# A change to a kernel

A Trainium2 kernel in Tile. Each change is traced through the code before it is run; then its result is given, and at the end why.

## The inputs

From the reference program:

~~~python
D_MODEL = 2048
BATCH = 1
SEQ = 512
DEPTH = 1
CTX_LEN = 256
GRID_W = 64
D_MIX = D_MODEL
W_CONV = D_MIX // 2
W_LRU = D_MIX - W_CONV
N_CONV_GROUPS = 16
N_LRU_HEADS = 16
LRU_HEAD_DIM = W_LRU // N_LRU_HEADS
CONV_A_WIDTH = 3
CONV_A_LEFT = 1
CONV_B_WIDTH = 4
CONV_B_LEFT = 2
LRU_C = 8.0
N_DIR = 2
D_IN_PROJ = 4 * W_CONV + 2 * W_LRU
EPS = 1e-6
kernel_name = "hybrid_conv_rglru_parallel_heads_dit"
_drawn_inputs = setup_inputs
def setup_inputs(seed: int = 0) -> dict:
    key = jax.random.key(seed)
    ks = jax.random.split(key, 20)
    f = jnp.float32
    nrm = lambda k, s, sc: jax.random.normal(k, s, f) * sc
    a0 = jax.random.uniform(ks[17], (DEPTH, N_DIR, W_LRU), f, 0.9, 0.999)
    s = a0 ** (1.0 / LRU_C)
    lru_lambda = jnp.log(s) - jnp.log1p(-s)
    return {
        "x": nrm(ks[0], (BATCH, SEQ, D_MODEL), 1.0),
        "c": nrm(ks[1], (BATCH, D_MODEL), 1.0),
        "ctx": nrm(ks[2], (BATCH, CTX_LEN, D_MODEL), 1.0),
        "c_ctx": nrm(ks[3], (D_MODEL,), 1.0),
        "norm_g": 1.0 + nrm(ks[4], (DEPTH, D_MODEL), 0.02),
        "w_ada": nrm(ks[5], (DEPTH, D_MODEL, 3 * D_MODEL), 0.5 * D_MODEL ** -0.5),
        "b_ada": nrm(ks[6], (DEPTH, 3 * D_MODEL), 0.02),
        "w_in": nrm(ks[7], (DEPTH, D_MODEL, D_IN_PROJ), D_MODEL ** -0.5),
        "w_conv_a": nrm(ks[8], (DEPTH, CONV_A_WIDTH, W_CONV), CONV_A_WIDTH ** -0.5),
        "w_conv_b": nrm(ks[9], (DEPTH, CONV_B_WIDTH, W_LRU), CONV_B_WIDTH ** -0.5),
        "b_conv_b": nrm(ks[10], (DEPTH, W_LRU), 0.02),
        "lru_wa": nrm(ks[11], (DEPTH, N_DIR, N_LRU_HEADS, LRU_HEAD_DIM, LRU_HEAD_DIM), LRU_HEAD_DIM ** -0.5),
        "lru_ba": nrm(ks[12], (DEPTH, N_DIR, W_LRU), 0.02),
        "lru_wx": nrm(ks[13], (DEPTH, N_DIR, N_LRU_HEADS, LRU_HEAD_DIM, LRU_HEAD_DIM), LRU_HEAD_DIM ** -0.5),
        "lru_bx": nrm(ks[14], (DEPTH, N_DIR, W_LRU), 0.02),
        "lru_lambda": lru_lambda,
        "w_out": nrm(ks[15], (DEPTH, D_MIX, D_MODEL), D_MIX ** -0.5),
        "final_g": 1.0 + nrm(ks[16], (D_MODEL,), 0.02),
    }
def setup_inputs(seed=0):
    import zlib
    import numpy as np
    out = dict(_drawn_inputs(seed))
    spreads = {}
    factors = {'norm_g': 5.216,
     'lru_ba': 200.0,
     'lru_bx': 200.0,
     'final_g': 22.976,
     'ctx': 48.584,
     'c_ctx': 64.0,
     'b_conv_b': 64.0,
     'lru_lambda': 24.328,
     'w_conv_b': 7.345,
     'lru_wa': 8.0,
     'lru_wx': 8.0}
    for name, (base, spread) in spreads.items():
        noise = np.random.default_rng([zlib.crc32(name.encode()), seed]).standard_normal(out[name].shape)
        drawn = base * np.exp(spread * noise) if base else spread * noise
        out[name] = __import__('jax').numpy.asarray(drawn.astype(out[name].dtype))
    for name, factor in factors.items():
        out[name] = (out[name] * factor).astype(out[name].dtype)
    return out
~~~

## The kernel

This version passes the check below.

~~~python
from contextlib import ExitStack
import concourse.bass as bass
import concourse.tile as tile
from concourse import mybir
from concourse._compat import with_exitstack
F32 = mybir.dt.float32
F32R = mybir.dt.float32r
AF = mybir.ActivationFunctionType
ALU = mybir.AluOpType
AX = mybir.AxisListType
PSUM = bass.MemoryType.PSUM
D = 2048
KT = D // 128
T = 512
TC = 256
TA = T + TC
NM = 8
GRID_W = 64
EPS = 1e-6
LRU_C = 8.0
PCOLS = [("ng", 16), ("bsc", 16), ("bsh", 16), ("c", 16), ("cc", 16), ("wca", 24), ("wcb", 32),
         ("bcb", 8), ("gb", 32), ("lam", 16)]
POFF = {}
_o = 0
for _n, _w in PCOLS:
    POFF[_n] = (_o, _w)
    _o += _w
NP = _o
A_TILES = [("c", 0), ("u", 0), ("b", 0), ("g", 0), ("c", 1), ("u", 1), ("b", 1)]
_REST = [("g", 1)] + [(n, m) for m in range(2, NM) for n in "cubg"]
N_FIRST = 3
BC_TILES = (_REST[:N_FIRST] + [("v", m) for m in range(NM)] + _REST[N_FIRST:]
            + [("q", m) for m in range(NM)])
NA = len(A_TILES)
W_OFF = {"b": 0, "c": 8, "u": 16, "g": 24, "v": 32, "q": 40}
N_BC = 2 * len(BC_TILES)
N_D = 32
N_GT = 32
NHC = 3
@with_exitstack
def tile_hybrid_layer(ctx, tc, xt, ct, xn, wada, wgt, bgt, wa_, wbc, wout, lruw, par, ident, fg, out):
    nc = tc.nc
    const = ctx.enter_context(tc.tile_pool(name="const", bufs=1))
    stage = ctx.enter_context(tc.tile_pool(name="stage", bufs=3))
    p_lat = tc.tile_pool(name="lat", bufs=16, side="right")
    p_ctx = tc.tile_pool(name="ctxp", bufs=16, side="right")
    s_lat, s_ctx = ExitStack(), ExitStack()
    hl = s_lat.enter_context(p_lat)
    hc = s_ctx.enter_context(p_ctx)
    ctx.enter_context(tc.manual_schedule())
    s_a = ExitStack()
    ta = s_a.enter_context(tc.tile_pool(name="ta", bufs=2))
    pa = ctx.enter_context(tc.tile_pool(name="pa", bufs=6, space=PSUM))
    def raw_tile():
        return stage.tile([128, 1024], F32, name="raw", bufs=5)
    def split(raw, n=1024):
        hi = stage.tile([128, 1024], F32R, name="whi", bufs=3)
        lo = stage.tile([128, 1024], F32R, name="wlo", bufs=3)
        nc.scalar.copy(hi[:, :n], raw[:, :n])
        nc.vector.tensor_tensor(lo[:, :n], raw[:, :n], hi[:, :n].bitcast(F32), op=ALU.subtract)
        return hi, lo
    def mm3(acc, wh, wl, h, n, first, last, **kw):
        nc.tensor.matmul(acc, wh, h[0][:, :n], start=first, stop=False, **kw)
        nc.tensor.matmul(acc, wh, h[1][:, :n], start=False, stop=False, **kw)
        nc.tensor.matmul(acc, wl, h[0][:, :n], start=False, stop=last, **kw)
    pt = const.tile([128, NP], F32, name="pt")
    nc.sync.dma_start(pt, par)
    idt = const.tile([128, 128], F32, name="idt")
    nc.sync.dma_start(idt, ident)
    def pc(name, i=0, n=1):
        o, w = POFF[name]
        return pt[:, o + i:o + i + n]
    xl, xc = [], []
    for k in range(KT):
        t = hl.tile([128, T], F32, name="xhi", bufs=17)
        nc.sync.dma_start(t, xt[k])
        xl.append(t)
    rawa, rawq = {}, {}
    def load_ada(g, p):
        t = ta.tile([128, 4, 256], F32, name="rada", bufs=8)
        nc.sync.dma_start(t.rearrange("p a b -> p (a b)"), wada[g, p])
        rawa[g, p] = t
    def load_wa(k):
        t = raw_tile()
        nc.sync.dma_start(t[:, :NA * 128], wa_[k])
        rawq["a", k] = t
    def load_xc(k):
        t = hc.tile([128, TC], F32, name="xchi", bufs=16 + NHC)
        nc.sync.dma_start(t, ct[k])
        xc.append(t)
    ones32 = const.tile([128, 32], F32, name="ones32")
    nc.vector.memset(ones32, 1.0)
    ones = const.tile([128, 128], F32, name="ones")
    nc.vector.memset(ones, 1.0)
    cmean = const.tile([128, 4], F32, name="cmean")
    nc.vector.memset(cmean[:, 0:2], 1.0 / (32 * D))
    nc.vector.memset(cmean[:, 2:4], 1.0 / D)
    cs = const.tile([128, KT, 32], F32, name="cs")
    nc.vector.memset(cs, 0.0)
    sg0 = const.tile([128, 32], F32, name="sg0")
    o_c = POFF["c"][0]
    nc.scalar.activation(sg0, pt[:, o_c:o_c + 32], AF.Sigmoid)
    for v in range(2):
        nc.vector.tensor_tensor(cs[:, :, v], pc("c", 0, 16) if v == 0 else pc("cc", 0, 16),
                                sg0[:, 16 * v:16 * v + 16], op=ALU.mult)
    bsc1 = const.tile([128, KT], F32, name="bsc1")
    nc.vector.tensor_scalar(bsc1, pc("bsc", 0, KT), 1.0, None, op0=ALU.add)
    lam = pc("lam", 0, 16)
    sp8 = const.tile([128, 16], F32, name="sp8")
    nsp8 = const.tile([128, 16], F32, name="nsp8")
    w0 = const.tile([128, 16], F32, name="w0")
    w1 = const.tile([128, 16], F32, name="w1")
    w2 = const.tile([128, 16], F32, name="w2")
    def softplus():
        nc.scalar.activation(w0, lam, AF.Abs)
        nc.scalar.activation(w0, w0, AF.Exp, scale=-1.0)
        nc.vector.tensor_scalar(w1, w0, 2.0, None, op0=ALU.add)
        nc.vector.reciprocal(w2, w1)
        nc.vector.tensor_tensor(w0, w0, w2, op=ALU.mult)
        nc.vector.tensor_tensor(w1, w0, w0, op=ALU.mult)
        nc.vector.tensor_scalar(w2, w1, 1.0 / 17, 1.0 / 15, op0=ALU.mult, op1=ALU.add)
        for j in range(13, 0, -2):
            nc.vector.tensor_tensor(w2, w2, w1, op=ALU.mult)
            nc.vector.tensor_scalar(w2, w2, 1.0 / j, None, op0=ALU.add)
        nc.vector.tensor_tensor(w2, w2, w0, op=ALU.mult)
        nc.vector.tensor_scalar(w0, lam, -1.0, 0.0, op0=ALU.mult, op1=ALU.max)
        nc.vector.scalar_tensor_tensor(w0, w2, 2.0, w0, op0=ALU.mult, op1=ALU.add)
        nc.vector.tensor_scalar(sp8, w0, LRU_C, None, op0=ALU.mult)
        nc.vector.tensor_scalar(nsp8, w0, -LRU_C, None, op0=ALU.mult)
    softplus()
    aux = pa.tile([128, 512], F32, name="bacc")
    acc = [pa.tile([128, 512], F32, name="bacc") for i in range(NA - 2)]
    accp = pa.tile([128, 2, 512], F32, name="plru", bufs=1)
    acc += [accp[:, 0, :], accp[:, 1, :]]
    cq = {}
    def rsqrt_cols(pool, ms, n, nm):
        s = pool.tile([128, n], F32, name="rq_s" + nm)
        r = pool.tile([128, n], F32, name="rq_r" + nm)
        u = pool.tile([128, n], F32, name="rq_u" + nm)
        nc.scalar.activation(s, ms, AF.Sqrt)
        nc.vector.reciprocal(r, s)
        nc.vector.tensor_tensor(u, r, r, op=ALU.mult)
        nc.vector.tensor_tensor(u, u, ms, op=ALU.mult)
        nc.vector.tensor_scalar(u, u, -0.5, 1.5, op0=ALU.mult, op1=ALU.add)
        nc.vector.tensor_tensor(r, r, u, op=ALU.mult)
        return r
    wsp = {}
    gq = [None]
    def split_a(k):
        wsp["a", k] = split(rawq.pop(("a", k)), NA * 128)
    for p in range(4):
        load_ada(0, p)
    load_wa(0)
    for p in range(4):
        load_ada(1, p)
    load_wa(1)
    gs = const.tile([128, KT, 2], F32, name="gs")
    sh = const.tile([128, KT, 2], F32, name="sh")
    hlat, hctx = [None] * KT, [None] * KT
    def ada(g, p):
        for j in range(4):
            nc.tensor.matmul(aux[32 * j:32 * j + 32, 0:256], cs[:, 4 * p + j, :], rawa[g, p][:, j, :],
                             start=p == 0, stop=p == 3, skip_group_check=True)
        if p == 3:
            st = ta.tile([128, 256], F32, name="sada")
            nc.scalar.copy(st, aux[:, 0:256])
            rawa["s", g] = st
    for k in range(KT):
        sq = ta.tile([128, T], F32, name="sq", bufs=4)
        nc.scalar.activation(sq, xl[k], AF.Square)
        j = k % 4
        nc.tensor.matmul(acc[6][32 * j:32 * j + 32, :], ones32, sq, start=k < 4, stop=k >= KT - 4,
                         skip_group_check=True)
    ssum = ta.tile([128, T], F32, name="sq", bufs=4)
    nc.vector.tensor_copy(ssum, acc[6])
    for j in range(4):
        nc.tensor.matmul(acc[5][:, 2 * j:2 * j + 2], ssum[:, 128 * j:128 * j + 128], cmean[:, 0:2],
                         start=True, stop=True, skip_group_check=True)
    ms = ta.tile([128, 4], F32, name="ms")
    nc.vector.tensor_scalar(ms, acc[5][:, 0:8:2], EPS, None, op0=ALU.add)
    rl = rsqrt_cols(ta, ms, 4, "l")
    ada(0, 0)
    for j in range(4):
        nc.tensor.transpose(acc[4][:, 128 * j:128 * j + 128], rl[:, j:j + 1].to_broadcast([128, 128]), idt)
    rinvB = ta.tile([128, T], F32, name="rinvB", bufs=1)
    nc.scalar.copy(rinvB, acc[4])
    for p in range(1, 4):
        ada(0, p)
    def ada_t(g):
        st = rawa["s", g]
        for h in range(2):
            nc.tensor.transpose(aux[:, 256 + 128 * h:384 + 128 * h], st[:, 128 * h:128 * h + 128], idt)
        m = ta.tile([128, 2, 2], F32, name="mods")
        v = aux[:, 256:512].rearrange("p (s q v) -> p s v q", s=2, q=4)[:, :, 0:2, :]
        nc.vector.tensor_reduce(m, v, axis=AX.X, op=ALU.add)
        nc.vector.tensor_scalar(gs[:, g, :], m[:, 0, :], bsc1[:, g:g + 1], pc("ng", g), op0=ALU.add, op1=ALU.mult)
        nc.vector.tensor_scalar(sh[:, g, :], m[:, 1, :], pc("bsh", g), None, op0=ALU.add)
    def make_h(k, v, x, rb, n, hi, lo):
        nc.vector.scalar_tensor_tensor(x, x, gs[:, k, v:v + 1], rb, op0=ALU.mult, op1=ALU.mult)
        nc.scalar.activation(hi, x, AF.Identity, bias=sh[:, k, v:v + 1])
        nc.vector.scalar_tensor_tensor(lo, x, sh[:, k, v:v + 1], hi.bitcast(F32), op0=ALU.add,
                                       op1=ALU.subtract)
    def h_lat(k):
        hi = hl.tile([128, T], F32R, name="xhi", bufs=17)
        lo = hl.tile([128, T], F32R, name="hlo")
        make_h(k, 0, xl[k], rinvB, T, hi, lo)
        hlat[k] = (hi, lo)
    def h_ctx(ks):
        for k in ks:
            nc.vector.scalar_tensor_tensor(xc[k], xc[k], gs[:, k, 1:2], cq["b"], op0=ALU.mult, op1=ALU.mult)
        for k in ks:
            hctx[k] = (hc.tile([128, TC], F32R, name="xchi", bufs=16 + NHC), hc.tile([128, TC], F32R, name="hclo"))
            nc.scalar.activation(hctx[k][0], xc[k], AF.Identity, bias=sh[:, k, 1:2])
        for k in ks:
            nc.vector.scalar_tensor_tensor(hctx[k][1], xc[k], sh[:, k, 1:2], hctx[k][0].bitcast(F32),
                                           op0=ALU.add, op1=ALU.subtract)
    def ctx_sq(k):
        t = ta.tile([128, TC], F32, name="sqc", bufs=4) if k else const.tile([128, TC], F32, name="sqc0")
        nc.scalar.activation(t, xc[k], AF.Square)
        if k == 0:
            cq["s"] = t
        else:
            nc.gpsimd.tensor_tensor(cq["s"], cq["s"], t, op=ALU.add)
    def ctx_stat():
        ps = pa.tile([128, 512], F32, name="bacc")
        for j in range(2):
            nc.tensor.matmul(ps[:, 2 * j:2 * j + 2], cq["s"][:, 128 * j:128 * j + 128], cmean[:, 2:4],
                             start=True, stop=True, skip_group_check=True)
        m2 = tq[0].tile([128, 2], F32, name="msc")
        nc.vector.tensor_scalar(m2, ps[:, 0:4:2], EPS, None, op0=ALU.add)
        cq["r"] = rsqrt_cols(tq[0], m2, 2, "c")
    def ctx_stat2():
        ps = pa.tile([128, 512], F32, name="bacc")
        for j in range(2):
            nc.tensor.transpose(ps[:, 128 * j:128 * j + 128], cq["r"][:, j:j + 1].to_broadcast([128, 128]), idt)
        cq["b"] = tq[0].tile([128, TC], F32, name="rinvC")
        nc.scalar.copy(cq["b"], ps[:, :TC])
    def main_a(k, j):
        hi, lo = wsp["a", k]
        s = slice(128 * j, 128 * j + 128)
        mm3(acc[j], hi[:, s], lo[:, s], hlat[k], T, k == 0, k == KT - 1)
    def piece_src(s):
        if s < N_BC:
            return wbc[s]
        return wout[s - N_BC]
    NS = N_BC + N_D
    def load_piece(s):
        t = raw_tile()
        nc.sync.dma_start(t, piece_src(s))
        rawq[s] = t
    def split_piece(s):
        raw = rawq.pop(s)
        if s >= N_BC:
            c = (s - N_BC) // 8
            r3 = raw.rearrange("p (k n) -> p k n", k=2)
            g = gq[0][:, None, 512 * c:512 * c + 512].to_broadcast([128, 2, 512])
            nc.vector.tensor_tensor(r3, r3, g, op=ALU.mult)
        wsp[s] = split(raw)
    ada_t(0)
    h_lat(0)
    split_a(0)
    ada(1, 0)
    ada(1, 1)
    for k in range(KT):
        if k + 2 < KT:
            for p in range(4):
                load_ada(k + 2, p)
            load_wa(k + 2)
        else:
            load_piece(k + 2 - KT)
            for kk in range(8 * (k - 14), 8 * (k - 14) + 8):
                load_xc(kk)
        main_a(k, 0)
        if k + 1 < KT:
            split_a(k + 1)
            ada(k + 1, 2)
            ada(k + 1, 3)
        else:
            split_piece(0)
        main_a(k, 1)
        if k + 1 < KT:
            ada_t(k + 1)
            h_lat(k + 1)
        for j in range(2, 6):
            main_a(k, j)
        if k + 2 < KT:
            ada(k + 2, 0)
            ada(k + 2, 1)
        main_a(k, 6)
    for kk in range(KT):
        ctx_sq(kk)
    split_piece(1)
    s_a.close()
    yp = ctx.enter_context(tc.tile_pool(name="yp", bufs=8, reuse_waits="tile"))
    gp = ctx.enter_context(tc.tile_pool(name="gp", bufs=1, reuse_waits="tile"))
    s_c = ExitStack()
    tq = [s_c.enter_context(tc.tile_pool(name="tcx", bufs=1, reuse_waits="tile"))]
    s_l = ExitStack()
    lp = [None]
    gacc = gp.tile([128, D], F32, name="gacc")
    nc.gpsimd.memset(gacc, 0.0)
    nc.sync.dma_start(gacc[0:1, :], bgt)
    yA = [None] * NM
    xb = [None] * NM
    cur = {}
    def rows(ap):
        return ap.rearrange("p (r w) -> p r w", w=GRID_W)
    def ev_c(m, ps):
        cur["c"] = tq[0].tile([128, T], F32, name="ctile")
        nc.scalar.copy(cur["c"], ps)
    def ev_u(m, ps):
        cu = tq[0].tile([128, T], F32, name="cutile")
        nc.vector.tensor_tensor(cu, cur["c"], ps, op=ALU.mult)
        y = yp.tile([128, T], F32, name="yA")
        yA[m] = y
        w = lambda j: pc("wca", 3 * m + j)
        yr, cr = rows(y), rows(cu)
        nc.vector.tensor_scalar(y, cu, w(1), None, op0=ALU.mult)
        nc.vector.scalar_tensor_tensor(yr[:, :, 1:], cr[:, :, :-1], w(0), yr[:, :, 1:], op0=ALU.mult, op1=ALU.add)
        nc.vector.scalar_tensor_tensor(yr[:, :, :-1], cr[:, :, 1:], w(2), yr[:, :, :-1], op0=ALU.mult, op1=ALU.add)
    def ev_b(m, ps):
        nc.vector.tensor_tensor(yA[m], yA[m], ps, op=ALU.mult)
    def gate(y, ps):
        sgt = tq[0].tile([128, T], F32, name="sgt", bufs=1)
        nc.scalar.activation(sgt, ps, AF.Sigmoid)
        nc.vector.tensor_tensor(sgt, sgt, ps, op=ALU.mult)
        nc.vector.tensor_tensor(y, y, sgt, op=ALU.mult)
    def ev_g(m, ps):
        gate(yA[m], ps)
    def ev_q(m, ps):
        gate(xb[m][:, :T], ps)
    def conv_b(o, x, m):
        w = lambda j: pc("wcb", 4 * m + j)
        nc.vector.tensor_scalar(o, x, w(2), pc("bcb", m), op0=ALU.mult, op1=ALU.add)
        for j, (so, si) in ((1, (slice(1, None), slice(None, -1))), (0, (slice(2, None), slice(None, -2))),
                            (3, (slice(None, -1), slice(1, None)))):
            nc.vector.scalar_tensor_tensor(o[:, :, so], x[:, :, si], w(j), o[:, :, so], op0=ALU.mult, op1=ALU.add)
    def ev_v(m, ps, psc):
        t = yp.tile([128, TA], F32, name="xb")
        xb[m] = t
        conv_b(rows(t[:, :T]), rows(ps), m)
        conv_b(t[:, None, T:], psc[:, None, :TC], m)
    EV = {"c": ev_c, "u": ev_u, "b": ev_b, "g": ev_g, "q": ev_q, "v": ev_v}
    lwq = {}
    def lw_load(m):
        t = lp[0].tile([128, 512], F32, name="lwr")
        nc.sync.dma_start(t, lruw[m])
        lwq[m] = t
    lru = {}
    def l_prep(m):
        raw = lwq.pop(m)
        hi = lp[0].tile([128, 512], F32R, name="lwh")
        lo = lp[0].tile([128, 512], F32R, name="lwl")
        nc.scalar.copy(hi, raw)
        nc.vector.tensor_tensor(lo, raw, hi.bitcast(F32), op=ALU.subtract)
        xs = []
        for h in range(2):
            a, b = slice(64 * h, 64 * h + 64), slice(64 - 64 * h, 128 - 64 * h)
            t = lp[0].tile([128, TA], F32R, name=f"xs{h}")
            nc.scalar.copy(t[a], xb[m][a])
            nc.vector.tensor_tensor(t[b], xb[m][a], t[a].bitcast(F32), op=ALU.subtract)
            xs.append(t)
        lru.update(w=(hi, lo), xs=xs)
    def l_gate(m, d, h):
        hi, lo = lru["w"]
        x = lru["xs"][h]
        if h == 0:
            lru["r", d] = lp[0].tile([128, TA], F32, name="lr", bufs=2)
            lru["i", d] = lp[0].tile([128, TA], F32, name="li", bufs=2)
        ps = pa.tile([128, 2, 512], F32, name="plru", bufs=1)
        pf = ps.rearrange("p a b -> p (a b)")
        s = slice(128 * (2 * d + h), 128 * (2 * d + h) + 128)
        nc.tensor.matmul(pf[:, 0:T], hi[:, s], x[:, 0:T], start=True, stop=False)
        nc.tensor.matmul(pf[:, T:TA], hi[:, s], x[:, T:TA], start=True, stop=False)
        nc.tensor.matmul(pf[:, 0:T], lo[:, s], x[:, 0:T], start=False, stop=True)
        nc.tensor.matmul(pf[:, T:TA], lo[:, s], x[:, T:TA], start=False, stop=True)
        b = pc("gb", 4 * m + 2 * d + h)
        o = slice(64 * h, 64 * h + 64)
        nc.scalar.activation(lru["r", d][o], pf[0:64, :TA], AF.Sigmoid, bias=b[0:64])
        nc.scalar.activation(lru["i", d][o], pf[64:128, :TA], AF.Sigmoid, bias=b[64:128])
    def l_ix(m, d):
        nc.gpsimd.tensor_tensor(lru["i", d], lru["i", d], xb[m], op=ALU.mult)
    def l_exp(m):
        for d in range(2):
            lru["t", d] = lp[0].tile([128, TA], F32, name="lt", bufs=2)
            nc.scalar.activation(lru["t", d], lru["r", d], AF.Tanh, scale=sp8[:, 2 * m + d:2 * m + d + 1])
        for d in range(2):
            nc.scalar.activation(lru["r", d], lru["r", d], AF.Exp, scale=nsp8[:, 2 * m + d:2 * m + d + 1])
    def l_mul(m):
        for d in range(2):
            x = lp[0].tile([128, TA], F32, name="lx")
            nc.gpsimd.tensor_tensor(x, lru["r", d], lru["r", d], op=ALU.mult)
            nc.vector.scalar_tensor_tensor(lru["t", d], x, 1.0, lru["t", d], op0=ALU.add, op1=ALU.mult)
    def l_sqrt(m):
        for d in range(2):
            nc.scalar.activation(lru["t", d], lru["t", d], AF.Sqrt)
    def l_scan(m):
        for d in range(2):
            a, b, i = lru["r", d], lru["t", d], lru["i", d]
            nc.vector.tensor_tensor(b, b, i, op=ALU.mult)
            if d == 0:
                nc.vector.tensor_tensor_scan(i[:, T:TA], a[:, T:TA], b[:, T:TA], 0.0, ALU.mult, ALU.add)
                nc.vector.tensor_tensor_scan(i[:, :T], a[:, :T], b[:, :T], i[:, TA - 1:TA], ALU.mult, ALU.add)
            else:
                nc.vector.tensor_tensor_scan(i[:, ::-1], a[:, ::-1], b[:, ::-1], 0.0, ALU.mult, ALU.add)
        nc.vector.tensor_tensor(xb[m][:, :T], lru["i", 0][:, :T], lru["i", 1][:, :T], op=ALU.add)
    gtq = {}
    def gt_load(i):
        t = raw_tile()
        nc.sync.dma_start(t, wgt[i])
        gtq[i] = t
    def gt_acc(i):
        k, h = divmod(i, 2)
        s = slice(1024 * h, 1024 * h + 1024)
        nc.vector.scalar_tensor_tensor(gacc[:, s], gtq.pop(i), cs[:, k, 0:1], gacc[:, s], op0=ALU.mult, op1=ALU.add)
    def gt_sum(j):
        p = pa.tile([128, 512], F32, name="bacc")
        s = slice(512 * j, 512 * j + 512)
        nc.tensor.matmul(p, ones, gacc[:, s], start=True, stop=True)
        nc.scalar.copy(gacc[:, s], p)
        gq[0] = gacc
    S_C0 = 2 * (N_FIRST + NM)
    bg = {}
    def at(step, f, *args):
        bg.setdefault(step, []).append((f, args))
    for m in range(NM):
        b = S_C0 + 7 * m
        if m:
            at(b, l_sqrt, m - 1)
        at(b, l_prep, m)
        if m:
            at(b + 1, l_scan, m - 1)
        for i in range(4):
            at(b + 1 + i, l_gate, m, i // 2, i % 2)
        at(b + 3, l_ix, m, 0)
        at(b + 5, l_ix, m, 1)
        at(b + 5, l_exp, m)
        if m + 1 < NM:
            at(b + 5, lw_load, m + 1)
        at(b + 6, l_mul, m)
    at(S_C0 + 7 * NM, l_sqrt, NM - 1)
    at(S_C0 + 7 * NM + 1, l_scan, NM - 1)
    for i in range(N_GT):
        at(3 + 2 * i, gt_load, i)
        at(4 + 2 * i, gt_acc, i)
    for j in range(4):
        at(3 + 2 * N_GT + j, gt_sum, j)
    at(2, ctx_stat)
    at(3, ctx_stat2)
    at(3, h_ctx, range(0, 3))
    at(4, h_ctx, range(3, 6))
    at(4, h_ctx, range(6, 9))
    at(5, h_ctx, range(9, 12))
    at(5, h_ctx, range(12, 15))
    at(5, h_ctx, range(15, 16))
    S_Y = S_C0 + 7 * NM + 2
    dp1 = []
    def open_dp1():
        s_l.close()
        dp1.append(ctx.enter_context(tc.tile_pool(name="dp1", bufs=8, reuse_waits="tile")))
        tq[0] = dp1[0]
    at(S_Y, open_dp1)
    for k in range(8):
        at(S_Y + (k >= 4), lambda k=k: y_split(dp1[0], k))
    evq = [lambda n=n, m=m, j=j: EV[n](m, acc[j]) for j, (n, m) in enumerate(A_TILES)]
    pend = None
    accs = {}
    yhl = [None] * KT
    s_y = ExitStack()
    qp = [None]
    def y_src(k):
        return yA[k] if k < NM else xb[k - NM][:, :T]
    def y_split(pool, k):
        hi = pool.tile([128, T], F32R, name="yhi")
        lo = pool.tile([128, T], F32R, name="ylo")
        nc.scalar.copy(hi, y_src(k))
        nc.vector.tensor_tensor(lo, y_src(k), hi.bitcast(F32), op=ALU.subtract)
        yhl[k] = (hi, lo)
    load_piece(2)
    for s in range(N_BC):
        ti, half = divmod(s, 2)
        n, m = BC_TILES[ti]
        if s + 3 < NS:
            load_piece(s + 3)
        if s == S_C0:
            s_ctx.close()
            s_c.close()
            lp[0] = s_l.enter_context(tc.tile_pool(name="lp", bufs=1, reuse_waits="tile"))
            tq[0] = lp[0]
            lw_load(0)
        if s + 2 < NS:
            split_piece(s + 2)
        for _ in range(min(len(evq), 4 if s == 0 else 2)):
            evq.pop(0)()
        hi, lo = wsp.pop(s)
        if half == 0:
            accs[ti] = [pa.tile([128, 512], F32, name="bacc")]
            if n == "v":
                accs[ti].append(pa.tile([128, 512], F32, name="bacc"))
        for k in range(8):
            kk = 8 * half + k
            w = slice(128 * k, 128 * k + 128)
            mm3(accs[ti][0], hi[:, w], lo[:, w], hlat[kk], T, kk == 0, kk == KT - 1)
        if n == "v":
            for k in range(8):
                kk = 8 * half + k
                w = slice(128 * k, 128 * k + 128)
                mm3(accs[ti][1][:, :TC], hi[:, w], lo[:, w], hctx[kk], TC, kk == 0, kk == KT - 1)
        if pend is not None:
            pn, pm, pacc = pend
            EV[pn](pm, *pacc)
            pend = None
        if half == 1:
            pend = (n, m, accs.pop(ti))
        for f, args in bg.pop(s, []):
            f(*args)
    assert not bg
    EV[pend[0]](pend[1], *pend[2])
    s_lat.close()
    dp = ctx.enter_context(tc.tile_pool(name="dp", bufs=8, side="right", reuse_waits="tile"))
    dr = ctx.enter_context(tc.tile_pool(name="dr", bufs=1, side="right", reuse_waits="tile"))
    xr = [dr.tile([128, D], F32, name=f"xr{t}") for t in range(4)]
    fgb = dr.tile([128, D], F32, name="fgb")
    ss = dr.tile([128, 4, 4], F32, name="ss")
    def d_ev(c, t, ps):
        s = slice(512 * c, 512 * c + 512)
        nc.vector.tensor_tensor(xr[t][:, s], xr[t][:, s], ps, op=ALU.add)
        sqd = dr.tile([128, 512], F32, name="dsq", bufs=1)
        nc.scalar.activation(sqd, xr[t][:, s], AF.Square, accum_out=ss[:, t, c:c + 1])
        if c < 3:
            nc.gpsimd.tensor_tensor(xr[t][:, s], xr[t][:, s], fgb[:, s], op=ALU.mult)
    fst = dr.tile([128, 4, 4], F32, name="fst")
    def fin0(t):
        a = fst[:, t, :]
        nc.vector.tensor_reduce(a[:, 0:1], ss[:, t, 0:3], axis=AX.X, op=ALU.add)
        nc.vector.tensor_scalar(a[:, 0:1], a[:, 0:1], 1.0 / D, EPS, op0=ALU.mult, op1=ALU.add)
    def fin(t):
        a = fst[:, t, :]
        ms, q, r = a[:, 1:2], a[:, 2:3], a[:, 3:4]
        nc.vector.tensor_scalar(ms, ss[:, t, 3:4], 1.0 / D, a[:, 0:1], op0=ALU.mult, op1=ALU.add)
        nc.scalar.activation(q, ms, AF.Sqrt)
        nc.vector.reciprocal(r, q)
        nc.vector.scalar_tensor_tensor(q, r, ms, r, op0=ALU.mult, op1=ALU.mult)
        nc.vector.tensor_scalar(q, q, -0.5, 1.5, op0=ALU.mult, op1=ALU.add)
        nc.vector.tensor_tensor(r, r, q, op=ALU.mult)
        o = xr[t]
        nc.scalar.activation(o[:, :1024], o[:, :1024], AF.Copy, scale=r)
        nc.vector.scalar_tensor_tensor(o[:, 1536:], o[:, 1536:], r, fgb[:, 1536:], op0=ALU.mult, op1=ALU.mult)
        nc.vector.tensor_scalar(o[:, 1024:1536], o[:, 1024:1536], r, None, op0=ALU.mult)
        nc.sync.dma_start(out[t][:, :1024], o[:, :1024])
        nc.sync.dma_start(out[t][:, 1024:], o[:, 1024:])
    pend = None
    tailw = {}
    for q in range(N_D):
        s = N_BC + q
        c, kp = divmod(q, 8)
        if s + 3 < NS:
            load_piece(s + 3)
        if s + 2 < NS:
            split_piece(s + 2)
        if kp == 0:
            accs = [pa.tile([128, 512], F32, name="bacc") for _ in range(2 if c % 2 else 4)]
            if c % 2:
                pp = pa.tile([128, 2, 512], F32, name="plru", bufs=1)
                accs += [pp[:, 0, :], pp[:, 1, :]]
        if q < 5:
            nc.sync.dma_start(*((xr[q], xn[q]) if q < 4 else (fgb, fg)))
        hi, lo = wsp.pop(s)
        def dmm(t, kp, hi, lo):
            for i in range(2):
                kk = 2 * kp + i
                yh, yl = yhl[kk]
                ts = slice(128 * t, 128 * t + 128)
                w = slice(512 * i, 512 * i + 512)
                nc.tensor.matmul(accs[t], yh[:, ts], hi[:, w], start=kk == 0, stop=False)
                nc.tensor.matmul(accs[t], yh[:, ts], lo[:, w], start=False, stop=False)
                nc.tensor.matmul(accs[t], yl[:, ts], hi[:, w], start=False, stop=kk == KT - 1)
        if c == 3 and kp >= 5:
            tailw[kp] = (hi, lo)
            if kp == 7:
                for t in range(4):
                    fin0(t)
                for t in range(4):
                    for kq in range(5, 8):
                        dmm(t, kq, *tailw[kq])
                    d_ev(3, t, accs[t])
                    fin(t)
        else:
            for t in range(4):
                dmm(t, kp, hi, lo)
        if c == 0:
            for k in range(2 * kp + 8, 2 * kp + 10):
                if k < KT:
                    y_split(dp, k)
        if pend is not None and kp < 4:
            d_ev(pend[0], kp, pend[1][kp])
            if kp == 3:
                pend = None
        if kp == 7:
            pend = (c, accs)
def _layout(np, x, c, ctx, c_ctx, norm_g, w_ada, b_ada, w_in, w_conv_a, w_conv_b, b_conv_b,
            lru_wa, lru_ba, lru_wx, lru_bx, lru_lambda, w_out, final_g):
    ca = np.ascontiguousarray
    a = {}
    a["xt"] = ca(x[0].T.reshape(KT, 128, T))
    a["ct"] = ca(ctx[0].T.reshape(KT, 128, TC))
    a["xn"] = ca(x[0].reshape(4, 128, D))
    w = w_ada[0]
    shp, scp, gtp = w[:, :D], w[:, D:2 * D], w[:, 2 * D:]
    g = np.stack([scp.reshape(4, 4, 128, KT, 128), shp.reshape(4, 4, 128, KT, 128)], axis=4)
    a["wada"] = ca(g.transpose(3, 0, 2, 1, 4, 5).reshape(KT, 4, 128, 1024))
    a["wgt"] = ca(gtp.reshape(KT, 128, 2, 1024).transpose(0, 2, 1, 3).reshape(2 * KT, 128, 1024))
    a["bgt"] = ca(b_ada[0, 2 * D:].reshape(1, D))
    wi = w_in[0].reshape(KT, 128, 48, 128)
    a["wa_"] = ca(wi[:, :, [W_OFF[n] + m for n, m in A_TILES], :].reshape(KT, 128, NA * 128))
    wb = wi[:, :, [W_OFF[n] + m for n, m in BC_TILES], :].reshape(2, 8, 128, len(BC_TILES), 128)
    a["wbc"] = ca(wb.transpose(3, 0, 2, 1, 4).reshape(N_BC, 128, 1024))
    wo = w_out[0].reshape(8, 2, 128, 4, 512)
    a["wout"] = ca(wo.transpose(3, 0, 2, 1, 4).reshape(N_D, 128, 1024))
    wl = np.stack([lru_wa[0], lru_wx[0]], axis=3).reshape(2, NM, 2, 64, 128)
    wl = wl.transpose(1, 3, 0, 2, 4).reshape(NM, 64, 512)
    a["lruw"] = ca(np.concatenate([wl, wl], axis=1))
    col = lambda v: v.reshape(-1, 128).T
    gb = np.concatenate([lru_ba[0].reshape(2, NM, 2, 64), lru_bx[0].reshape(2, NM, 2, 64)], axis=3)
    parts = {
        "ng": col(norm_g[0]), "bsc": col(b_ada[0, D:2 * D]), "bsh": col(b_ada[0, :D]), "c": col(c[0]),
        "cc": col(c_ctx), "wca": w_conv_a[0].reshape(3, NM, 128).transpose(2, 1, 0).reshape(128, 24),
        "wcb": w_conv_b[0].reshape(4, NM, 128).transpose(2, 1, 0).reshape(128, 32), "bcb": col(b_conv_b[0]),
        "gb": gb.transpose(3, 1, 0, 2).reshape(128, 32),
        "lam": lru_lambda[0].reshape(2, NM, 128).transpose(2, 1, 0).reshape(128, 16),
    }
    a["par"] = ca(np.concatenate([parts[n] for n, _ in PCOLS], axis=1))
    a["ident"] = np.eye(128, dtype=np.float32)
    a["fg"] = ca(np.broadcast_to(final_g, (128, D)))
    return a
_ORDER = ["xt", "ct", "xn", "wada", "wgt", "bgt", "wa_", "wbc", "wout", "lruw", "par", "ident", "fg"]
def kernel(**inputs):
    import numpy as np
    import concourse.bacc as _bacc
    from concourse.bass_utils import run_bass_kernel_spmd as _run
    a = _layout(np, **{k: np.asarray(v) for k, v in inputs.items()})
    nc = _bacc.Bacc("TRN2", target_bir_lowering=False, num_devices=1)
    args = [nc.dram_tensor("in_" + n, a[n].shape, mybir.dt.from_np(a[n].dtype), kind="ExternalInput").ap()
            for n in _ORDER]
    o = nc.dram_tensor("out_0", (4, 128, D), F32, kind="ExternalOutput").ap()
    with tile.TileContext(nc) as tc:
        tile_hybrid_layer(tc, *args, o)
    r = _run(nc, [{"in_" + n: a[n] for n in _ORDER}], core_ids=[0])
    return r.results[0]["out_0"].reshape(1, T, D)
~~~

## The check

Each version is built for the chip and then run in the instruction-level simulator with its race detector on. The run must end, and the outputs must be finite and agree with the reference within bounds. A version can fail by a data race, a semaphore race, a deadlock, NaN or inf, wrong values, a read of memory that it has not written, or a refusal by the build. The simulator fills memory that was never written with NaN and refuses most reads of bytes that still belong to an earlier tile. Tile gives a tile its slot at its first write; tiles of one tag take their slots in the order in which the code first writes them, while other ready work may be reordered; a deadlock over slots is found when the kernel is built.

## Change 1, to the kernel above

~~~diff
--- before.py
+++ after.py
@@ -61,12 +61,10 @@
         return hi, lo
     def mm3(acc, wh, wl, h, n, first, last, **kw):
         nc.tensor.matmul(acc, wh, h[0][:, :n], start=first, stop=False, **kw)
-        nc.tensor.matmul(acc, wh, h[1][:, :n], start=False, stop=False, **kw)
-        nc.tensor.matmul(acc, wl, h[0][:, :n], start=False, stop=last, **kw)
+        nc.tensor.matmul(acc, wl, h[0][:, :n], start=False, stop=False, **kw)
+        nc.tensor.matmul(acc, wh, h[1][:, :n], start=False, stop=last, **kw)
     pt = const.tile([128, NP], F32, name="pt")
-    nc.sync.dma_start(pt, par)
     idt = const.tile([128, 128], F32, name="idt")
-    nc.sync.dma_start(idt, ident)
     def pc(name, i=0, n=1):
         o, w = POFF[name]
         return pt[:, o + i:o + i + n]
@@ -74,6 +72,9 @@
     for k in range(KT):
         t = hl.tile([128, T], F32, name="xhi", bufs=17)
         nc.sync.dma_start(t, xt[k])
+        if k == 5:
+            nc.sync.dma_start(pt, par)
+            nc.sync.dma_start(idt, ident)
         xl.append(t)
     rawa, rawq = {}, {}
     def load_ada(g, p):
@@ -180,12 +181,13 @@
     nc.vector.tensor_scalar(ms, acc[5][:, 0:8:2], EPS, None, op0=ALU.add)
     rl = rsqrt_cols(ta, ms, 4, "l")
     ada(0, 0)
+    ada(0, 1)
     for j in range(4):
         nc.tensor.transpose(acc[4][:, 128 * j:128 * j + 128], rl[:, j:j + 1].to_broadcast([128, 128]), idt)
     rinvB = ta.tile([128, T], F32, name="rinvB", bufs=1)
     nc.scalar.copy(rinvB, acc[4])
-    for p in range(1, 4):
-        ada(0, p)
+    ada(0, 2)
+    ada(0, 3)
     def ada_t(g):
         st = rawa["s", g]
         for h in range(2):
@@ -215,7 +217,7 @@
             nc.vector.scalar_tensor_tensor(hctx[k][1], xc[k], sh[:, k, 1:2], hctx[k][0].bitcast(F32),
                                            op0=ALU.add, op1=ALU.subtract)
     def ctx_sq(k):
-        t = ta.tile([128, TC], F32, name="sqc", bufs=4) if k else const.tile([128, TC], F32, name="sqc0")
+        t = ta.tile([128, TC], F32, name="sqc", bufs=15) if k else const.tile([128, TC], F32, name="sqc0")
         nc.scalar.activation(t, xc[k], AF.Square)
         if k == 0:
             cq["s"] = t
@@ -299,7 +301,6 @@
     lp = [None]
     gacc = gp.tile([128, D], F32, name="gacc")
     nc.gpsimd.memset(gacc, 0.0)
-    nc.sync.dma_start(gacc[0:1, :], bgt)
     yA = [None] * NM
     xb = [None] * NM
     cur = {}
@@ -445,6 +446,7 @@
         at(4 + 2 * i, gt_acc, i)
     for j in range(4):
         at(3 + 2 * N_GT + j, gt_sum, j)
+    at(1, lambda: nc.sync.dma_start(gacc[0:1, :], bgt))
     at(2, ctx_stat)
     at(3, ctx_stat2)
     at(3, h_ctx, range(0, 3))
@@ -559,8 +561,11 @@
         if s + 2 < NS:
             split_piece(s + 2)
         if kp == 0:
-            accs = [pa.tile([128, 512], F32, name="bacc") for _ in range(2 if c % 2 else 4)]
-            if c % 2:
+            if pend is not None:
+                for t in range(2):
+                    d_ev(pend[0], t, pend[1][t])
+            accs = [pa.tile([128, 512], F32, name="bacc") for _ in range(2 if c == 1 else 4)]
+            if c == 1:
                 pp = pa.tile([128, 2, 512], F32, name="plru", bufs=1)
                 accs += [pp[:, 0, :], pp[:, 1, :]]
         if q < 5:
@@ -592,9 +597,9 @@
             for k in range(2 * kp + 8, 2 * kp + 10):
                 if k < KT:
                     y_split(dp, k)
-        if pend is not None and kp < 4:
-            d_ev(pend[0], kp, pend[1][kp])
-            if kp == 3:
+        if pend is not None and kp < 2:
+            d_ev(pend[0], kp + 2, pend[1][kp + 2])
+            if kp == 1:
                 pend = None
         if kp == 7:
             pend = (c, accs)
~~~

### Trace

1. The hunks in order.
- `mm3`: the second and third matmuls swap, and `stop=last` moves to the `wh`·`h[1]` product. It touches the accumulator banks only.
- The `pt` and `idt` DMAs move behind `xt[5]` on the sync queue.
- `ada(0, 1)` moves ahead of the four `rl` transposes. It touches `aux` and `acc[4]`.
- Tag `sqc` in pool `ta` goes from 4 to 15 buffers.
- The `bgt` DMA into `gacc[0:1, :]` moves from setup to background step 1.
- Phase D: `plru` serves only c=1, while c=0, 2 and 3 take four `bacc` tiles. Two `d_ev` calls are issued at kp 0 before the new accumulators, and two follow at kp 0 and 1.

2. `mm3`. The first product still carries `start=first` and the last one written carries `stop=last`. The three products per k are the same three, summed in another order. The PSUM page of the Trainium skill has the first matmul of a group clear the written bits and the others accumulate; that shape is kept. `hlat[k]` holds both halves before `main_a(k, ...)` is issued. This closes with only a rounding difference.

3. `pt` and `idt`. Who reads them first? `nc.scalar.activation(sg0, pt[:, o_c:o_c + 32], AF.Sigmoid)` comes after the whole `for k in range(KT)` loop, so the DMA at k=5 precedes it in code and Tile draws the dependency. `pc` only builds slices when called. `idt` is first read in the `rl` transposes, later still. Neither DMA waits on anything that needs a later entry of the sync queue.

4. `ada(0, 1)`. Its operands are `rawa[0, 1]`, loaded by `for p in range(4): load_ada(0, p)`, and `cs`. The group in `aux` runs p=0 with start, then 1, 2, and 3 with stop, the same order as before. The transposes write `acc[4]`, another bank, so their bit clearing cannot touch the open group in `aux`. `st` is copied at p==3, after `ada(0, 3)`, and before `ada_t(0)`. This place is sound.

5. `bgt`. `gacc` is zeroed by the gpsimd memset, and the DMA then overwrites row 0. Step 1 pops at the end of s=1; the first accumulation is `at(4 + 2 * i, gt_acc, i)` with i=0, at step 4. Order in code is memset, DMA, accumulate, all on tracked bytes. `gt_sum` starts at 3 + 64 = 67. Key 1 is popped, so `assert not bg` holds. The bias arrives once, before every reader.

6. Phase D slots. `bacc` has 6 slots and `plru` one two-bank tile, 8 banks in all.
- c=0 takes 4 `bacc`. At q=8, `d_ev(0,0)` and `d_ev(0,1)` come first, then c=1 takes 2 `bacc` plus `plru`. At kp 0 and 1, `d_ev(0,2)` and `d_ev(0,3)` run and `pend` becomes None.
- At q=16, `d_ev(1,0)` and `d_ev(1,1)` free c=1's two `bacc`; c=2 takes four of the six. Tiles 2 and 3 of c=1, in `plru`, leave at kp 0 and 1.
- At q=24, c=2 holds 4 and 2 are free. `d_ev(2,0)` and `d_ev(2,1)` are issued before the new writes, so c=3's four tiles find 2 free slots and the 2 just evacuated. Those evacuations wait only on c=2's matmuls at kp 7, already earlier on TensorE. Can the slots form a cycle? No: no waited instruction stands behind its waiter.

7. Phase D values. Does `d_ev(2, 2)` still read the right list? `pend[1]` keeps c=2's list when `accs` is rebound. Each t of each c is evacuated once: 0 and 1 before, then `kp + 2` = 2 and 3. `xr[q]` is loaded at q=0..3 and `fgb` at q=4, ahead of q=8. `fin0` reads `ss[:, t, 0:3]` at kp 7 of c=3, after columns 0 to 2 exist. The `plru` tile of c=1 is reused by nobody.

8. `sqc`. `for kk in range(KT): ctx_sq(kk)` makes 15 tiles of that tag, so none waits for an earlier one and ordering gets looser, not tighter. Does the space hold while `ta`, `lat` and `ctxp` are open together? Bytes per partition, small tiles rounded up to 32:
- `const`: pt 768, idt 512, ones32 128, ones 512, cmean 32, cs 2048, sg0 128, bsc1 64, five 16-column tiles 320, gs 128, sh 128, sqc0 1024. Sum 5792.
- `stage`: raw 5·4096, whi 3·4096, wlo 3·4096. Sum 45056.
- `lat`: xhi 17·2048 = 34816, hlo 16·2048 = 32768. Sum 67584.
- `ctxp`: xchi 19·1024 = 19456, hclo 16·1024 = 16384. Sum 35840.
- `ta`: rada 8·4096 = 32768, sq 8192, ms 64, three rsqrt tags 192, rinvB 2048, sada 2048, mods 64, sqc 15·1024 = 15360. Sum 60736.

The total is 5792 + 45056 + 67584 + 35840 + 60736 = 215008.

9. Against the limit. The SBUF page of the Trainium skill gives 224 KiB active less 16 KiB of descriptor scratch, about 208 KiB, or 212992 bytes. The total stands 2016 bytes above it. With 4 buffers it was 203744, which fitted with 9248 to spare; the change adds 11264.

10. Cross-check with other stretches of the passing code. In the early BC stretch, `const`, `stage`, `lat` and `ctxp` give 154272; `yp` adds 8·2048 + 8·3072 = 40960, `gp` 8192, and `tcx` roughly 7.3 KB: about 210700. The D stretch is `const` 5792, `stage` 45056, `yp` 40960, `gp` 8192, `dp1` 34816, `dp` 32768 and `dr` about 43136, again about 210700. Both stay just below 212992, in accord with that limit.

11. One doubt remains. `hclo` is first written after `s_a.close()`. If a pool took room only per tag as tags are first written, 16384 bytes would not coexist with `ta`, and 198624 would fit. The printed lines do not show how a pool reserves its region; one region per open pool, sized for all its tags, is the ordinary reading, and `ctxp` is open across the whole of `ta`.

12. Weighing. The reordered matmuls, moved DMAs, early `ada(0, 1)` and phase D evacuation all close by code order and slot counts. The one place that does not close is `bufs=15`: on a whole-pool reservation, `ta` beside `lat` and `ctxp` exceeds the usable partition by 2016 bytes, which the build would meet before anything runs. The forecast is a refusal for lack of space, with a pass as the alternative if room is taken per tag or the scratch is smaller.

Verdict before the run: the build refuses it (chance of passing: 40 in 100).

### Result

The version was refused by the build.

~~~text
ValueError: Not enough space for pool "ta" with 59.3125 kb per partition, max_allocated=0 in MemoryType.SB. There was 57.1875 kb per partition left
  Pool allocated at kernel.py:52
  line 652, in kernel: tile_hybrid_layer(tc, *args, o)
~~~

## Trying a fix

Steps 8 and 9 found it: pool "ta" at 60736 bytes is the message's 59.3125 kb. Only 57.1875 kb remained, so it overshoots by 2176 bytes, 160 more than step 9 computed. A repair must drop three `sqc` buffers; 12 is the largest count that fits.

~~~diff
--- before.py
+++ after.py
@@ -218,5 +218,5 @@
                                            op0=ALU.add, op1=ALU.subtract)
     def ctx_sq(k):
-        t = ta.tile([128, TC], F32, name="sqc", bufs=15) if k else const.tile([128, TC], F32, name="sqc0")
+        t = ta.tile([128, TC], F32, name="sqc", bufs=12) if k else const.tile([128, TC], F32, name="sqc0")
         nc.scalar.activation(t, xc[k], AF.Square)
         if k == 0:
~~~

With 12 buffers `ta` needs 57664 bytes, or 56.3125 kb, which leaves 0.875 kb free. The last three of the 15 squares wait for early gpsimd additions, which wait only on earlier squares, so no slot cycle arises. The remaining risk is a second fault hidden by the refusal, in the moved DMAs or the phase D evacuation; their orders and slot counts close on rereading, so a pass is likely. Chance of passing: 90 in 100.

The patched version passed the check.

The pass confirms that `ta` now fits and that nothing behind the refusal failed; the patched version was not run on a chip. The patch cures the fault, keeps eight of the eleven added buffers and gives up three, so three squares wait for a slot again. "A repair must drop three `sqc` buffers" is too strong: one fewer `rada` buffer would also free 4096 bytes, though that was not run. The other hunks were not tested alone.

## Why change 1 failed

The rule follows from the message taken with step 8's sums: a pool is refused when the sum of all its tags' buffers exceeds what the open pools leave. Tags first written later count too: without `hclo` in `ctxp`, `ta` would have fitted. Before the change, `bufs=4` kept `ta` at 49472 bytes. The build refuses this version, so no program exists and nothing reaches a chip.

The trace in hindsight. The forecast was right. Steps 8 and 9 decided it, and step 8's 60736 for `ta` is exact.

Step 9's "2016 bytes above it" is false by the message: 60736 − 58560 = 2176; step 12 repeats it. Its "9248 to spare" should be 58560 − 49472 = 9088. The 160 bytes between are not explained by the printed lines.

Step 7's "0 and 1 before, then `kp + 2`" fails for c=3, which is evacuated by `d_ev(3, t, accs[t])`. Step 6's "wait only on c=2's matmuls at kp 7" omits earlier VectorE work such as `split_piece`, ahead in the same queue; the patched version passed with that order.

Step 11 left open how a pool reserves its room; the message settles it for whole pools.

To carry over. When a change raises `bufs` of a tag, adds a tag or enlarges a tile, add up the whole pool in bytes beside every pool open at the same time, counting tags first written only after the pool in question closes.
